# A change to a kernel

A Trainium2 kernel in Tile. Each change is traced through the code before it is run; then its result is given, and at the end why.

## The inputs

From the reference program:

~~~python
D_MODEL = 1024
BATCH = 1
SEQ = 1024
DEPTH = 1
ATT_HEAD_DIM = 64
ATT_HEADS = (D_MODEL // 2) // ATT_HEAD_DIM
ATT_W = ATT_HEADS * ATT_HEAD_DIM
IDX_HEADS = 4
IDX_DIM = 64
TOPK_MAX = 256
Q_BLOCK = 128
HG_KDIM = 128
HG_VDIM = 128
HG_HEADS = (D_MODEL // 2) // HG_VDIM
HG_W = HG_HEADS * HG_VDIM
HG_CHUNK = 64
MIX_W = ATT_W + HG_W
D_FF = 4 * D_MODEL
ROPE_THETA = 10000.0
ALPHA = (2.0 * DEPTH) ** 0.25
BETA = (8.0 * DEPTH) ** -0.25
LN_EPS = 1e-5
RMS_EPS = 1e-6
SPLIT_SIZES = (ATT_W, ATT_W, ATT_W,
               IDX_HEADS * IDX_DIM, IDX_DIM, IDX_HEADS,
               HG_HEADS * HG_KDIM, HG_HEADS * HG_KDIM,
               HG_W, HG_W)
N_IN_COLS = sum(SPLIT_SIZES)
kernel_name = "hymba_dsa_hgrn2_deepnorm"
_drawn_inputs = setup_inputs
def setup_inputs(seed: int = 0) -> dict:
    key = jax.random.key(seed)
    ks = jax.random.split(key, 12)
    f32 = jnp.float32
    x = jax.random.normal(ks[0], (BATCH, SEQ, D_MODEL), f32)
    w_in = jax.random.normal(ks[1], (DEPTH, D_MODEL, N_IN_COLS), f32) * D_MODEL ** -0.5
    w_o = jax.random.normal(ks[2], (DEPTH, MIX_W, D_MODEL), f32) * (MIX_W ** -0.5 * BETA)
    lb_logits = jax.random.normal(ks[3], (DEPTH + 1, HG_HEADS, HG_KDIM), f32) * 0.5
    hg_norm_g = 1.0 + 0.02 * jax.random.normal(ks[4], (DEPTH, HG_HEADS, HG_VDIM), f32)
    ln1_g = 1.0 + 0.02 * jax.random.normal(ks[5], (DEPTH, D_MODEL), f32)
    ln1_b = 0.02 * jax.random.normal(ks[6], (DEPTH, D_MODEL), f32)
    w_up = jax.random.normal(ks[7], (DEPTH, D_MODEL, D_FF), f32) * D_MODEL ** -0.5
    w_down = jax.random.normal(ks[8], (DEPTH, D_FF, D_MODEL), f32) * (D_FF ** -0.5 * BETA)
    ln2_g = 1.0 + 0.02 * jax.random.normal(ks[9], (DEPTH, D_MODEL), f32)
    ln2_b = 0.02 * jax.random.normal(ks[10], (DEPTH, D_MODEL), f32)
    return {"x": x, "w_in": w_in, "w_o": w_o, "lb_logits": lb_logits, "hg_norm_g": hg_norm_g,
            "ln1_g": ln1_g, "ln1_b": ln1_b, "w_up": w_up, "w_down": w_down,
            "ln2_g": ln2_g, "ln2_b": ln2_b}
def setup_inputs(seed=0):
    import zlib
    import numpy as np
    out = dict(_drawn_inputs(seed))
    spreads = {}
    factors = {}
    for name, (base, spread) in spreads.items():
        noise = np.random.default_rng([zlib.crc32(name.encode()), seed]).standard_normal(out[name].shape)
        drawn = base * np.exp(spread * noise) if base else spread * noise
        out[name] = __import__('jax').numpy.asarray(drawn.astype(out[name].dtype))
    for name, factor in factors.items():
        out[name] = (out[name] * factor).astype(out[name].dtype)
    return out
~~~

## The kernel

This version passes the check below.

~~~python
from contextlib import ExitStack
import concourse.bass as bass
import concourse.tile as tile
from concourse import mybir
from concourse._compat import with_exitstack
F32 = mybir.dt.float32
F32R = mybir.dt.float32r
I32 = mybir.dt.int32
U8 = mybir.dt.uint8
I8 = mybir.dt.int8
F16 = mybir.dt.float16
AF = mybir.ActivationFunctionType
OP = mybir.AluOpType
AX = mybir.AxisListType
PSUM = bass.MemoryType.PSUM
DRAM = bass.MemoryType.DRAM
S = 1024
DM = 1024
P = 128
NT = S // P
NK = DM // P
H = 8
HD = 64
IH = 4
GH = 4
DFF = 4096
TOPK = 256
ALPHA = 2.0 ** 0.25
LN_EPS = 1e-5
RMS_EPS = 1e-6
NEG = -1.0e30
OUTCAST = -1.0e38
HUGE = 3.0e38
CQ, CK, CV, CI, CHQ, CHF, CHI, CHG = 0, 512, 1024, 1536, 1860, 2372, 2884, 3396
NI = 324
TC = {"schedule_with_timeline_sim": True}
@with_exitstack
def layer(ctx, tc, x, w_in, w_o, lb_logits, hg_norm_g, ln1_g, ln1_b, w_up, w_down, ln2_g, ln2_b,
          rope_tab, turn_tab, ident_c, causal_c, level_c, block_c, out, probe=None):
    nc = tc.nc
    PE, ACT, DVE, POOL = nc.tensor, nc.scalar, nc.vector, nc.gpsimd
    def dma(dst, src):
        return nc.sync.dma_start(dst, src)
    def rows(ap, c0, c1, k0, nk):
        return ap[k0 * P:(k0 + nk) * P, c0:c1].rearrange("(a p) n -> p a n", p=P)
    def spread(ap, n):
        return bass.AP(tensor=ap.tensor, offset=ap.offset, ap=[[0, P], [1, n]])
    w_in, w_o, w_up, w_down, x = w_in[0], w_o[0], w_up[0], w_down[0], x[0]
    out = out[0]
    base = ctx.enter_context(tc.tile_pool(name="base", bufs=1))
    psum = ctx.enter_context(tc.tile_pool(name="psum", bufs=1, space=PSUM))
    dram = ctx.enter_context(tc.tile_pool(name="dram", bufs=1, space=DRAM))
    def bank(tag, bufs, shape=(P, 512), name="ps"):
        return psum.tile(list(shape), F32, name=name, tag=tag, bufs=bufs)
    def mm_bank(shape=(P, 512)):
        return bank("mm", 4, shape)
    def tr_bank(shape=(P, 4, P)):
        return bank("tr", 2, shape)
    def ou_bank(shape=(P, 512)):
        return bank("ou", 2, shape)
    ident = base.tile([P, P], F32, name="ident")
    dma(ident, ident_c)
    def xt_tile():
        return base.tile([P, 4, NK, P], F32R, name="xt", tag="xt", bufs=4)
    def split_out(hi, lo, src, eng=None):
        first = ACT.activation(hi, src, AF.Copy)
        (eng or DVE).tensor_tensor(lo, src, hi.bitcast(F32), op=OP.subtract)
        return first
    def behind(a, b):
        tc.add_manual_dep(a.ins, b.ins.name, mybir.DependencyInfo(
            mybir.DependencyClass.Sync, mybir.DependencyReason.DATA), reason="order of the work")
    lo_count = [0]
    def weight(srcs, shape, pool_every=2, after=None, halves=False, pool=None):
        raw = (pool or base).tile([P] + shape, F32, name="wraw", tag="wraw", bufs=4 if pool else 2)
        off = 0
        for s in srcs:
            n = s.shape[-1]
            if len(shape) == 2:
                dma(raw[:, :, off:off + n], s)
            else:
                dma(raw[:, off:off + n], s)
            off += n
        w = base.tile([P, 2] + shape, F32R, name="w", tag="w", bufs=5)
        lo_count[0] += 1
        eng = POOL if pool_every and lo_count[0] % pool_every == 0 else DVE
        if halves:
            for a in range(shape[0]):
                hi, lo = [w[:, i, a].rearrange("p (x h d) -> p x h d", x=2, d=32) for i in range(2)]
                split_out(hi, lo, raw[:, a].rearrange("p (h x d) -> p x h d", x=2, d=32), eng)
            return w
        hi = split_out(w[:, 0], w[:, 1], raw, eng)
        if after is not None:
            behind(hi, after)
        return w
    def mm3(ps, ah, al, bh, bl, first, last):
        PE.matmul(ps, ah, bh, start=first, stop=False)
        PE.matmul(ps, ah, bl, start=False, stop=False)
        PE.matmul(ps, al, bh, start=False, stop=last)
    XH = [xt_tile(), xt_tile()]
    XL = [xt_tile(), xt_tile()]
    es_s = ctx.enter_context(ExitStack())
    s_pool = es_s.enter_context(tc.tile_pool(name="s_pool", bufs=1, reuse_waits="tile"))
    score = [s_pool.tile([P, P * (3 + j)], F32, name=f"score{j}") for j in range(6)]
    causal = s_pool.tile([P, 2 * P], F32, name="causal")
    es_t = ctx.enter_context(ExitStack())
    tk = es_t.enter_context(tc.tile_pool(name="tk", bufs=1, reuse_waits="tile"))
    es_a0 = ctx.enter_context(ExitStack())
    a0 = es_a0.enter_context(tc.tile_pool(name="a0", bufs=1, reuse_waits="tile"))
    cs = a0.tile([P, NT, 3, 32], F32, name="cs")
    es_x = ctx.enter_context(ExitStack())
    xp = es_x.enter_context(tc.tile_pool(name="xp", bufs=1, reuse_waits="tile", side="right"))
    es_k = ctx.enter_context(ExitStack())
    def turn_x(t):
        xn = xp.tile([P, DM], F32, name="xn", bufs=5)
        dma(xn, x[t * P:(t + 1) * P, :])
        for g in range(2):
            ps = tr_bank()
            for i in range(4):
                PE.transpose(ps[:, i], xn[:, (4 * g + i) * P:(4 * g + i + 1) * P], ident)
            split_out(XH[t // 4][:, t % 4, 4 * g:4 * g + 4, :], XL[t // 4][:, t % 4, 4 * g:4 * g + 4, :], ps)
    def in_weights(segs, pool_every=1, pool=None):
        n = sum(b - a for a, b in segs)
        return [weight([rows(w_in, a, b, 2 * kp, 2) for a, b in segs], [2, n], pool_every, pool=pool) for kp in range(4)]
    def natural(segs, evac, ws=None):
        n = sum(b - a for a, b in segs)
        ws = ws or in_weights(segs)
        for pr in range(4):
            ps = [mm_bank((P, n)) for _ in range(2)]
            for k in range(NK):
                w = ws[k // 2]
                for i in range(2):
                    t = 2 * pr + i
                    mm3(ps[i], XH[t // 4][:, t % 4, k, :], XL[t // 4][:, t % 4, k, :],
                        w[:, 0, k % 2, :], w[:, 1, k % 2, :], k == 0, k == NK - 1)
            for i in range(2):
                evac(2 * pr + i, ps[i])
            yield
    def turned(c0, dst):
        ws = [weight([rows(w_in, c0, c0 + 512, 2 * kp, 2)], [2, 512], 1, halves=True) for kp in range(4)]
        for g in range(2):
            for i in range(2):
                ps = [mm_bank() for _ in range(2)]
                for k in range(NK):
                    w = ws[k // 2]
                    for b in range(2):
                        sl = slice((2 * b + g) * P, (2 * b + g + 1) * P)
                        mm3(ps[b].rearrange("p (t n) -> p t n", t=4), w[:, 0, k % 2, sl], w[:, 1, k % 2, sl],
                            XH[i][:, :, k, :], XL[i][:, :, k, :], k == 0, k == NK - 1)
                n = slice(i * 512, (i + 1) * 512)
                for b in range(2):
                    u = kq.tile([P, 512], F32, name="ru", bufs=2)
                    v = kq.tile([P, 512], F32, name="rv", bufs=2)
                    DVE.tensor_tensor(u, ps[b], tab[:, 0, n], op=OP.mult)
                    DVE.tensor_tensor(v, ps[1 - b], tab[:, 1, n], op=OP.mult)
                    POOL.tensor_tensor(u, u, v, op=OP.add if b else OP.subtract)
                    parts = kq.tile([P, 2, 512], F32R, name="rparts", bufs=2)
                    split_out(parts[:, 0], parts[:, 1], u)
                    for j in range(2):
                        dma(dst[j, 4 * g:4 * g + 4, b, :, n], parts[:, j].bitcast(F32))
                yield
    def transposed(segs, evac):
        ws = [weight([rows(w_in, a, b, 2 * kp, 2) for a, b in segs], [2, 512], 1) for kp in range(4)]
        for c in range(4):
            ps = [mm_bank() for _ in range(2)]
            for k in range(NK):
                w = ws[k // 2]
                sl = slice(c * P, (c + 1) * P)
                for i in range(2):
                    mm3(ps[i].rearrange("p (t n) -> p t n", t=4), w[:, 0, k % 2, sl], w[:, 1, k % 2, sl],
                        XH[i][:, :, k, :], XL[i][:, :, k, :], k == 0, k == NK - 1)
            for i in range(2):
                evac(c, i, ps[i])
            yield
    first, irs = [], {}
    iqs = ikh = ikl = iw = None
    def idx_evac(t, ps):
        nonlocal iqs, ikh, ikl, iw
        pv = ps[:, :320].rearrange("p (h b d) -> p h b d", h=5, b=2)
        t1 = a0.tile([P, 5, 2, 32], F32, name="rope1", bufs=2)
        t2 = a0.tile([P, 5, 2, 32], F32, name="rope2", bufs=2)
        DVE.tensor_tensor(t1, pv, cs[:, t, 0:1, :].unsqueeze(1).to_broadcast([P, 5, 2, 32]), op=OP.mult)
        for b in range(2):
            DVE.tensor_tensor(t2[:, :, b, :], pv[:, :, 1 - b, :], cs[:, t, 1 + b:2 + b, :].to_broadcast([P, 5, 32]),
                              op=OP.mult)
        if t == 0:
            iqs = a0.tile([P, IH, 768], F32R, name="iqs")
            ikh = a0.tile([P, S], F32R, name="ikh")
            ikl = a0.tile([P, S], F32R, name="ikl")
            iw = a0.tile([P, NT, IH], F32, name="iw")
        rr = a0.tile([P, 5, 2, HD], F32, name="ir", bufs=4)
        for i, eng in enumerate((DVE, POOL)):
            eng.tensor_tensor(rr[:, :, i].rearrange("p h (b d) -> p h b d", b=2), t1, t2, op=OP.add)
        rr = rr.rearrange("p h i d -> p h (i d)")
        first.append(ACT.activation(iw[:, t, :], ps[:, 320:324], AF.Copy, scale=0.0625))
        irs[t] = rr
    def turn_idx(t):
        rr, sl = irs.pop(t), slice(t * P, (t + 1) * P)
        tp = tr_bank((P, P))
        PE.transpose(tp, rr[:, 4], ident)
        split_out(ikh[:, sl], ikl[:, sl], tp)
        if t >= 2:
            sq = slice((t - 2) * P, (t - 1) * P)
            tp = tr_bank()
            for h in range(IH):
                PE.transpose(tp[:, h], rr[:, h], ident)
            ACT.activation(iqs[:, :, sq], tp, AF.Copy)
            DVE.tensor_tensor(iqs[64:, :, sq], tp[64:], iqs[64:, :, sq].bitcast(F32), op=OP.subtract)
    turn_x(0)
    turn_x(1)
    ws = in_weights([(CI, CI + NI)], 2, xp)
    dma(cs, rope_tab)
    ig = natural([(CI, CI + NI)], idx_evac, ws)
    for pr in range(4):
        if pr < 3:
            turn_x(2 * pr + 2)
            turn_x(2 * pr + 3)
        next(ig)
        if pr:
            turn_idx(2 * pr - 2)
            turn_idx(2 * pr - 1)
    es_x.close()
    kq = es_k.enter_context(tc.tile_pool(name="kq", bufs=1, reuse_waits="tile", side="right"))
    tab = kq.tile([P, 2, S], F32, name="tab")
    behind(dma(tab, turn_tab), first[5])
    behind(dma(causal, causal_c), first[7])
    def logits():
        turn_idx(6)
        turn_idx(7)
        for j in range(6):
            t = j + 2
            W = P * (t + 1)
            for h in range(IH):
                for c0 in range(0, W, 512):
                    n = min(512, W - c0)
                    ps = ou_bank()
                    PE.matmul(ps[:, :n], iqs[:, h, j * P:(j + 1) * P], ikh[:, c0:c0 + n], start=True, stop=False)
                    PE.matmul(ps[:, :n], iqs[:, h, j * P:(j + 1) * P], ikl[:, c0:c0 + n], start=False, stop=True)
                    sl = slice(c0, c0 + n)
                    r = kq.tile([P, 512], F32, name="relu", bufs=2)
                    ACT.activation(r[:, :n], ps[:, :n], AF.Relu)
                    if h == 0:
                        DVE.tensor_scalar(score[j][:, sl], r[:, :n], iw[:, t, h:h + 1], None, op0=OP.mult)
                    else:
                        DVE.scalar_tensor_tensor(score[j][:, sl], r[:, :n], iw[:, t, h:h + 1], score[j][:, sl],
                                                 op0=OP.mult, op1=OP.add)
                yield
            POOL.affine_select(score[j][:, t * P:], score[j][:, t * P:], pattern=[[-1, P]], compare_op=OP.is_ge,
                               fill=OUTCAST, base=0, channel_multiplier=1)
    qd = dram.tile([2, H, 2, 32, S], F32, name="qd")
    kd = dram.tile([2, H, 2, 32, S], F32, name="kd")
    vd = dram.tile([S, 512], F32, name="vd")
    NB = 4
    junk = tk.tile([P, S], U8, name="junk")
    equal = tk.tile([P, S], F16, name="equal")
    pos = tk.tile([P, S], F16, name="pos")
    thr = tk.tile([P, 6], F32, name="thr")
    rest = tk.tile([P, 6], F32, name="rest")
    wide = [P * (3 + j) for j in range(6)]
    def reach(j, at, op, res):
        DVE.tensor_scalar(junk[:, :wide[j]], score[j], at, 0.0, op0=op, op1=OP.add, accum_out=res)
    def topk_counts():
        cnt = tk.tile([P, NB], F32, name="cnt")
        cand = tk.tile([P, NB], I32, name="cand")
        acc = tk.tile([P, NB], I32, name="acc")
        cur = thr[:, :NB].bitcast(I32)
        for j in range(NB):
            reach(j, 0.0, OP.is_ge, cnt[:, j:j + 1])
        DVE.tensor_scalar(cur, cnt, float(TOPK), -1.0, op0=OP.is_lt, op1=OP.mult)
        yield
        for b in range(30, -1, -1):
            DVE.tensor_scalar(cand, cur, 1 << b, None, op0=OP.bitwise_xor)
            for j in range(NB):
                reach(j, cand[:, j:j + 1].bitcast(F32), OP.is_ge, cnt[:, j:j + 1])
            DVE.tensor_scalar(acc, cnt, float(TOPK), None, op0=OP.is_ge)
            DVE.copy_predicated(cur, acc, cand)
            yield
    def topk_signs():
        n = 6 - NB
        sjunk = tk.tile([P, S], I8, name="sjunk")
        cnt = tk.tile([P, n], F32, name="scnt")
        cand = tk.tile([P, n], I32, name="scand")
        cur = tk.tile([P, n], I32, name="scur")
        acc = tk.tile([P, n], I32, name="sacc")
        need = tk.tile([P, n], F32, name="need")
        for j in range(n):
            DVE.memset(need[:, j:j + 1], float(2 * TOPK - wide[NB + j]))
        def signs(bias):
            for j in range(n):
                ACT.activation(sjunk[:, :wide[NB + j]], score[NB + j], AF.Sign,
                               bias=0.0 if bias is None else bias[:, j:j + 1], scale=1.0,
                               accum_out=cnt[:, j:j + 1])
        signs(None)
        DVE.tensor_tensor(cnt, cnt, need, op=OP.is_lt)
        DVE.tensor_scalar(cur, cnt, -1.0, None, op0=OP.mult)
        DVE.tensor_scalar(cur, cur, -(1 << 31), None, op0=OP.bitwise_xor)
        yield
        for b in range(30, -1, -1):
            DVE.tensor_scalar(cand, cur, 1 << b, None, op0=OP.bitwise_xor)
            signs(cand.bitcast(F32))
            DVE.tensor_tensor(acc, cnt, need, op=OP.is_ge)
            DVE.copy_predicated(cur, acc, cand)
            yield
        t = thr[:, NB:]
        DVE.tensor_scalar(t.bitcast(I32), cur, -(1 << 31), None, op0=OP.bitwise_xor)
        least = tk.tile([P, n], F32, name="least")
        for j in range(n):
            w = wide[NB + j]
            reach(NB + j, t[:, j:j + 1], OP.is_gt, cnt[:, j:j + 1])
            for c in range(0, w, 512):
                hide = tk.tile([P, 512], F32, name="hide")[:, :min(512, w - c)]
                sc = score[NB + j][:, c:min(w, c + 512)]
                DVE.tensor_scalar(hide, sc, t[:, j:j + 1], HUGE, op0=OP.is_le, op1=OP.mult)
                DVE.tensor_tensor_reduce(hide, hide, sc, 1.0, least[:, j:j + 1] if c else HUGE, op0=OP.add,
                                         op1=OP.min, accum_out=least[:, j:j + 1])
            yield
        DVE.tensor_scalar(acc, cnt, float(TOPK), None, op0=OP.is_ge)
        DVE.copy_predicated(t, acc, least)
        yield
    def select(js):
        for j in js:
            w = wide[j]
            reach(j, thr[:, j:j + 1], OP.is_gt, rest[:, j:j + 1])
            DVE.tensor_scalar(rest[:, j:j + 1], rest[:, j:j + 1], -1.0, float(TOPK), op0=OP.mult, op1=OP.add)
            DVE.tensor_scalar(equal[:, :w], score[j], thr[:, j:j + 1], None, op0=OP.is_equal)
            DVE.tensor_tensor_scan(pos[:, :w], equal[:, :w], equal[:, :w], 0.0, op0=OP.add, op1=OP.max)
            DVE.scalar_tensor_tensor(equal[:, :w], pos[:, :w], rest[:, j:j + 1], equal[:, :w], op0=OP.is_le,
                                     op1=OP.mult)
            DVE.scalar_tensor_tensor(score[j], score[j], thr[:, j:j + 1], equal[:, :w], op0=OP.is_gt, op1=OP.add)
            DVE.tensor_scalar(score[j], score[j], -1.0, -NEG, op0=OP.add, op1=OP.mult)
            yield
    def topk_a():
        yield from topk_counts()
        yield from select(range(NB))
    def topk_b():
        yield from topk_signs()
        yield from select(range(NB, 6))
    level = block = normg = lbs = oml = None
    def hgrn_consts():
        nonlocal level, block, normg, lbs, oml
        level = a1.tile([P, 5, 32], U8, name="level")
        levelf = a1.tile([P, 5, 32], F32, name="levelf")
        dma(levelf, level_c)
        DVE.tensor_copy(level, levelf)
        block = a1.tile([P, 32], F32, name="block")
        dma(block, block_c)
        normg = a1.tile([P, 512], F32, name="normg")
        dma(normg, spread(hg_norm_g, 512))
        lbs = a1.tile([P, 2, GH], F32, name="lbs")
        oml = a1.tile([P, GH], F32, name="oml")
        raw = a1.tile([8, P], F32, name="lbraw")
        dma(raw, lb_logits.rearrange("r h k -> (r h) k"))
        ps = tr_bank((P, 8))
        PE.transpose(ps, raw, ident[:8, :8])
        e = a1.tile([P, 2, GH], F32, name="lbe")
        m = a1.tile([P, GH], F32, name="lbm")
        ACT.activation(e.rearrange("p r h -> p (r h)"), ps, AF.Copy)
        DVE.tensor_tensor(m, e[:, 0], e[:, 1], op=OP.max)
        DVE.tensor_tensor(e, e, m.unsqueeze(1).to_broadcast([P, 2, GH]), op=OP.subtract)
        ACT.activation(e, e, AF.Exp)
        DVE.tensor_tensor(m, e[:, 0], e[:, 1], op=OP.add)
        DVE.reciprocal(m, m)
        DVE.tensor_tensor(lbs[:, 0], e[:, 0], m, op=OP.mult)
        DVE.tensor_scalar(oml, lbs[:, 0], -1.0, 1.0, op0=OP.mult, op1=OP.add)
    def hi_evac(t, ps):
        ACT.activation(HI[:, t, :], ps, AF.Copy)
    hgp = {}
    def hgrn_evac(pair):
        def evac(c, half, ps):
            h = 2 * pair + c // 2
            if c % 2 == 0:
                q = a1.tile([P, 4, P], F32, name="hgq", bufs=5)
                ACT.activation(q.rearrange("p c n -> p (c n)"), ps, AF.Copy)
                hgp[h, half, "q"] = q
            else:
                f = a1.tile([P, 512], F32, name="hgf", bufs=3)
                ACT.activation(f, ps, AF.Sigmoid)
                POOL.tensor_scalar(f, f, oml[:, h:h + 1], lbs[:, 0, h:h + 1], op0=OP.mult, op1=OP.add)
                hgp[h, half, "f"] = f
        return evac
    state = {}
    def rms_scale(ss, n, eps):
        POOL.tensor_scalar(ss, ss, 1.0 / n, eps, op0=OP.mult, op1=OP.add)
        POOL.tensor_tensor(ss, ss, mhalf[:, :1].to_broadcast(list(ss.shape)), op=OP.pow)
    mhalf = base.tile([P, 1], F32, name="mhalf")
    POOL.memset(mhalf, -0.5)
    def hgrn_unit(h, half):
        hg_bank = tr_bank if h % 2 else ou_bank
        q, f = hgp.pop((h, half, "q")), hgp.pop((h, half, "f"))
        kk = a1.tile([P, 4, P], F32, name="hgk", bufs=4)
        kf = kk.rearrange("p c n -> p (c n)")
        qf = q.rearrange("p c n -> p (c n)")
        tot = a1.tile([P, 512], F32, name="hgt", bufs=4)
        A = hgA[half]
        D = a1.tile([P, 4, 32], F32, name="hgD", bufs=4)
        POOL.tensor_scalar(kf, f, -1.0, 1.0, op0=OP.mult, op1=OP.add)
        hs = slice(h * P, (h + 1) * P)
        T, off = [f], 0
        for li in range(7):
            n = 256 >> li
            t2 = T[-1].rearrange("p (b two) -> p b two", two=2)
            T.append(tot[:, off:off + n])
            POOL.tensor_tensor(T[-1], t2[:, :, 0], t2[:, :, 1], op=OP.mult)
            off += n
        def blocks(m, n, at, by):
            lv = hg_bank((P, 4, n))
            for c in range(4):
                for i in at:
                    PE.matmul(lv[i:i + m, c], kk[:, c, i:i + m], q[:, c, i + by:i + by + n], start=True, stop=True)
            return lv
        lv = blocks(32, 32, range(0, P, 32), 0)
        DVE.tensor_tensor(qf, qf, f, op=OP.mult)
        DVE.tensor_tensor(D, lv, block.unsqueeze(1).to_broadcast([P, 4, 32]), op=OP.mult)
        yield
        for li in range(7):
            m = 1 << li
            nb = 256 // m
            if li < 5:
                lv = blocks(32, 32, range(0, P, 32), 0)
            else:
                lv = blocks(m, m, range(0, P, 2 * m), m)
            t2 = T[li].rearrange("p (b two) -> p b two", two=2)
            qv = qf.rearrange("p (b two m) -> p b two m", two=2, m=m)
            kv = kf.rearrange("p (b two m) -> p b two m", two=2, m=m)
            DVE.tensor_tensor(qv[:, :, 1, :], qv[:, :, 1, :], t2[:, :, 0:1].to_broadcast([P, nb, m]), op=OP.mult)
            DVE.tensor_tensor(kv[:, :, 0, :], kv[:, :, 0, :], t2[:, :, 1:2].to_broadcast([P, nb, m]), op=OP.mult)
            if li < 5:
                DVE.copy_predicated(D, level[:, li:li + 1, :].to_broadcast([P, 4, 32]), lv)
            if li == 4:
                for i in range(0, P, 32):
                    POOL.tensor_copy(A[i:i + 32, :, i:i + 32], D[i:i + 32])
            if li > 4:
                for i in range(0, P, 2 * m):
                    ACT.activation(A[i:i + m, :, i + m:i + 2 * m], lv[i:i + m], AF.Copy)
            yield
        T = T[-1]
        tp = hg_bank((P, 4, P))
        for c in range(4):
            PE.transpose(tp[:, c], kk[:, c], ident)
        kt = a1.tile([P, 4, P], F32, name="hgkt", bufs=1)
        ACT.activation(kt, tp, AF.Copy)
        U = hg_bank((P, 4, P))
        nu = 4 if half == 0 else 3
        for c in range(nu):
            PE.matmul(U[:, c], kt[:, c], HI[:, 4 * half + c, hs], start=True, stop=True)
        st = []
        for c in range(4):
            st.append(state.get(h))
            if c < nu:
                s = a1.tile([P, P], F32, name="hgst", bufs=9)
                if state.get(h) is None:
                    DVE.tensor_copy(s, U[:, c])
                else:
                    DVE.scalar_tensor_tensor(s, state[h], T[:, c:c + 1], U[:, c], op0=OP.mult, op1=OP.add)
                state[h] = s
        yield
        o = hg_bank((P, 4, P))
        for c in range(4):
            PE.matmul(o[:, c], A[:, c], HI[:, 4 * half + c, hs], start=True, stop=st[c] is None)
            if st[c] is not None:
                PE.matmul(o[:, c], q[:, c], st[c], start=False, stop=True)
        ss = a1.tile([P, 4], F32, name="hgss", bufs=4)
        for c in range(4):
            sq = a1.tile([P, P], F32, name="hgsq", bufs=2)
            ACT.activation(sq, o[:, c], AF.Square, accum_out=ss[:, c:c + 1])
        rms_scale(ss, P, RMS_EPS)
        for c in range(4):
            DVE.scalar_tensor_tensor(HI[:, 4 * half + c, hs], o[:, c], ss[:, c:c + 1], normg[:, hs],
                                     op0=OP.mult, op1=OP.mult)
        yield
    def hgrn():
        live = []
        for n in range(25):
            if n % 5 == 0 and n // 5 < GH:
                live.append(zip(hgrn_unit(n // 5, 0), hgrn_unit(n // 5, 1)))
            for u in live:
                next(u, None)
            yield
    def v_evac(t, ps):
        r = a1.tile([P, 512], F32, name="vr", bufs=1)
        ACT.activation(r, ps, AF.Copy)
        dma(vd[t * P:(t + 1) * P, :], r)
    def gates(pair, pool, **kw):
        c0 = CHG + 256 * pair
        ws = [weight([rows(w_in, c0, c0 + 256, 4 * kp, 4)], [4, 256], 1) for kp in range(2)]
        for q in range(4):
            ps = [mm_bank((P, 256)) for _ in range(2)]
            for k in range(NK):
                w = ws[k // 4]
                for i in range(2):
                    t = 2 * q + i
                    mm3(ps[i], XH[t // 4][:, t % 4, k, :], XL[t // 4][:, t % 4, k, :],
                        w[:, 0, k % 4, :], w[:, 1, k % 4, :], k == 0, k == NK - 1)
            for i in range(2):
                hv = HI[:, 2 * q + i, 256 * pair:256 * pair + 256]
                g = pool.tile([P, 256], F32, name="gate", bufs=2, **kw)
                ACT.activation(g, ps[i], AF.Sigmoid)
                DVE.tensor_tensor(g, g, ps[i], op=OP.mult)
                POOL.tensor_tensor(hv, hv, g, op=OP.mult)
            yield
    def hgrn_cols(pair):
        return [(c + h * P, c + (h + 1) * P) for h in (2 * pair, 2 * pair + 1) for c in (CHQ, CHF)]
    groups = {1: lambda: turned(CK, kd), 5: lambda: turned(CQ, qd),
              9: lambda: natural([(CHI, CHI + 512)], hi_evac),
              13: lambda: transposed(hgrn_cols(0), hgrn_evac(0)),
              17: lambda: transposed(hgrn_cols(1), hgrn_evac(1)),
              21: lambda: natural([(CV, CV + 512)], v_evac),
              25: lambda: gates(0, a1)}
    def even(gen, a, b, n):
        return gen, {at: n * (at - a) // (b - a) for at in range(a + 1, b + 1)}, b
    side = [even(logits(), 0, 2, 25), even(topk_a(), 2, 18, 36), even(topk_b(), 2, 22, 38),
            (hgrn(), {15: 4, 16: 5, 17: 9, 18: 10, 19: 14, 20: 15, 21: 21, 22: 25}, 22)]
    done = [0] * len(side)
    for at in range(1, 29):
        if at in groups:
            g = groups[at]()
        if at == 9:
            es_k.close()
            es_a0.close()
            es_h = ctx.enter_context(ExitStack())
            h_pool = es_h.enter_context(tc.tile_pool(name="h_pool", bufs=1, reuse_waits="tile", side="right"))
            HI = h_pool.tile([P, NT, 512], F32, name="HI")
            es_a1 = ctx.enter_context(ExitStack())
            a1 = es_a1.enter_context(tc.tile_pool(name="a1", bufs=1, reuse_waits="tile"))
            hgA = [a1.tile([P, 4, P], F32, name=f"hgA{i}") for i in range(2)]
            for i in range(2):
                POOL.memset(hgA[i], 0.0)
            hgrn_consts()
        next(g, None)
        for i, (gen, upto, end) in enumerate(side):
            while done[i] < upto.get(at, 0):
                next(gen, None)
                done[i] += 1
            if at == end:
                for _ in gen:
                    pass
        if probe and "score" in probe and at == 2:
            for j in range(6):
                dma(probe["score"][j * P:(j + 1) * P, :P * (3 + j)], score[j])
    if probe and "hgo" in probe:
        for t in range(NT):
            dma(probe["hgo"][t * P:(t + 1) * P, :], HI[:, t, :])
    if probe and "bias" in probe:
        for j in range(6):
            dma(probe["bias"][j * P:(j + 1) * P, :P * (3 + j)], score[j])
    g1 = gates(1, base, tag="wraw")
    next(g1)
    es_a1.close()
    es_t.close()
    MH, ML = [None] * 2, [None] * 2
    def turn_hg():
        for t in range(NT):
            if t % 4 == 0:
                MH[t // 4], ML[t // 4] = xt_tile(), xt_tile()
            ps = tr_bank()
            for i in range(4):
                PE.transpose(ps[:, i], HI[:, t, i * P:(i + 1) * P], ident)
            split_out(MH[t // 4][:, t % 4, 4:, :], ML[t // 4][:, t % 4, 4:, :], ps)
            yield
    es_b = ctx.enter_context(ExitStack())
    qp = es_b.enter_context(tc.tile_pool(name="qp", bufs=1, reuse_waits="tile"))
    bp = es_b.enter_context(tc.tile_pool(name="bp", bufs=1, reuse_waits="tile"))
    scale = HD ** -0.5
    PT, LAG, FT = 8, 2, 5
    pairs, probs, parts = {}, {}, {}
    def fetch(hp, after=None):
        qs = qp.tile([P, 2, S], F32R, name="qs", bufs=2)
        for j in range(2):
            dma(qs[j * HD:(j + 1) * HD].bitcast(F32), qd[j, 2 * hp:2 * hp + 2].rearrange("h x d s -> (x d) h s"))
        ks = []
        for hh in range(2):
            ks.append(base.tile([P, 2, S], F32R, name="ks", tag="w", bufs=5))
            for r in range(2):
                d = dma(ks[hh][r * HD:(r + 1) * HD].bitcast(F32), kd[:, 2 * hp + hh].rearrange("j x d s -> (x d) j s"))
                if after is not None:
                    behind(d, after)
        va = bq.tile([P, NT, P], F32, name="va", bufs=2) if hp else bp.tile([P, NT, P], F32, name="va0")
        dma(va, vd[:, hp * P:(hp + 1) * P].rearrange("(t p) n -> p t n", p=P))
        pairs[hp] = {"ks": ks, "qs": qs, "va": va}
    def scores(hp, t):
        ks, qs = pairs[hp]["ks"], pairs[hp]["qs"]
        W = P * (t + 1)
        mask = causal[:, P:] if t == 0 else causal if t == 1 else score[t - 2]
        cuts = 1 if W <= 512 else 2
        n = W // cuts
        if "sums" not in pairs[hp]:
            pairs[hp]["sums"] = bp.tile([P, NT, 2], F32, name="sums", bufs=2)
        sums = pairs[hp]["sums"][:, t]
        mx = bp.tile([P, 2, 2], F32, name="mx", bufs=4)
        nm = bp.tile([P, 2], F32, name="nm", bufs=4)
        pr = [bp.tile([P, S], F32, name="pr", bufs=4) if t > 3 else bp.tile([P, 512], F32, name="prs", bufs=4)
              for _ in range(2)]
        for hh in range(2):
            for ci in range(cuts):
                c = slice(ci * n, (ci + 1) * n)
                ps = mm_bank()
                PE.matmul(ps[:, :n], qs[:, hh, t * P:(t + 1) * P], ks[hh][:, 0, c], start=True, stop=False)
                PE.matmul(ps[:, :n], qs[:, hh, t * P:(t + 1) * P], ks[hh][:, 1, c], start=False, stop=True)
                DVE.tensor_tensor_reduce(pr[hh][:, c], ps[:, :n], mask[:, c], 1.0, mx[:, 0, hh:hh + 1] if ci else -HUGE,
                                         op0=OP.add, op1=OP.max, accum_out=mx[:, ci, hh:hh + 1])
        POOL.tensor_scalar(nm, mx[:, cuts - 1], -scale, None, op0=OP.mult)
        for hh in range(2):
            pairs[hp]["last"] = ACT.activation(pr[hh][:, :W], pr[hh][:, :W], AF.Exp, bias=nm[:, hh:hh + 1],
                                               scale=scale, accum_out=sums[:, hh:hh + 1])
        probs[hp, t] = pr
    def turn(hp, m, c):
        parts[hp, m, c] = []
        for hh in range(2):
            pt = bp.tile([P, 2, 2, P], F32, name="pt", bufs=PT)
            tp = tr_bank((P, 2, 2, P))
            n = 4 if c < m else 3
            for i in range(2):
                for g in range(2 * c, 2 * c + 2 if c < m or i else 2 * c + 1):
                    PE.transpose(tp[:, g % 2, i], probs[hp, 2 * m + i][hh][:, g * P:(g + 1) * P], ident)
            if c < m:
                cp = [(pt.rearrange("p g t n -> p (g t n)"), tp.rearrange("p g t n -> p (g t n)"))]
            else:
                cp = [(pt[:, 0], tp[:, 0]), (pt[:, 1, 1], tp[:, 1, 1])]
            for d, u in cp:
                if hh:
                    ACT.activation(d, u, AF.Copy)
                else:
                    DVE.tensor_copy(d, u)
            parts[hp, m, c].append(pt)
    def gather(n, hp, m, c):
        half, i = divmod(2 * m, 4)
        if c == 0 and i == 0:
            pairs[hp]["o", half] = ou_bank((P, 4, P))
        o, va, pt = pairs[hp]["o", half], pairs[hp]["va"], parts.pop((hp, m, c))
        for g in (0, 1) if c < m else (1, 0):
            for hh in range(2):
                sl = slice(hh * HD, (hh + 1) * HD)
                lhs = va[:, 2 * c + g, sl]
                if m == 0:
                    if g == 1:
                        PE.matmul(o[sl, i], va[:, 0, sl], pt[hh][:, 0, 0], start=True, stop=True)
                    PE.matmul(o[sl, i + 1], lhs, pt[hh][:, g, 1], start=g == 1, stop=g == 0)
                elif c < m or g == 0:
                    PE.matmul(o[sl, i:i + 2], lhs, pt[hh][:, g], start=c == 0 and g == 0, stop=c == m)
                else:
                    PE.matmul(o[sl, i + 1], lhs, pt[hh][:, 1, 1], start=False, stop=False)
        if c == m and i == 2:
            sums = pairs[hp]["sums"][:, 4 * half:4 * half + 4]
            wide = bq.tile([P, 4, 2, HD], F32, name="wide", bufs=2)
            DVE.reciprocal(sums, sums)
            POOL.tensor_copy(wide, sums.unsqueeze(3).to_broadcast([P, 4, 2, HD]))
            late.append((n, hp, half, o, wide))
    late = []
    def normalise(due, hp, half, o, wide):
        ps = tr_bank()
        for i in range(4):
            PE.matmul(ps[:, i], wide[:, i].rearrange("p h d -> p (h d)"), ident, start=True, stop=True)
        r = bq.tile([P, 4, P], F32, name="recip", bufs=2)
        ACT.activation(r, ps, AF.Copy)
        DVE.tensor_tensor(r, o, r, op=OP.mult)
        split_out(MH[half][:, :, hp, :], ML[half][:, :, hp, :], r, POOL)
    units = [(hp, m) for hp in range(H // 2) for m in (0, 2, 1, 3)]
    plan, before = [], []
    for u, (hp, m) in enumerate(units):
        turns = [("turn", hp, m, c) for c in range(m + 1)]
        plan += [("scores", hp, 2 * m)] + before[:int(len(before) * 0)]
        plan += [("scores", hp, 2 * m + 1)] + before[int(len(before) * 0):]
        before = turns
    plan += before
    turned_ = [p for p in plan if p[0] == "turn"]
    fetch(0)
    hgt = turn_hg()
    next(g1)
    nt = ns = 0
    for n, (kind, hp, *u) in enumerate(plan):
        if kind == "scores":
            scores(hp, *u)
            if ns < 4:
                next(hgt)
                next(hgt)
            if ns < 2:
                next(g1)
            if ns == 4:
                for _ in hgt:
                    pass
                es_h.close()
                bq = es_b.enter_context(tc.tile_pool(name="bq", bufs=1, reuse_waits="tile", side="right"))
            if (ns == 4 or ns > 8 and u[0] == FT) and hp < 3:
                fetch(hp + 1, pairs[hp]["last"])
            ns += 1
        else:
            turn(hp, *u)
            nt += 1
            if nt > LAG:
                gather(nt, *turned_[nt - 1 - LAG][1:])
                if late and late[0][0] + 2 <= nt:
                    normalise(*late.pop(0))
    for p in turned_[nt - LAG:]:
        gather(nt, *p[1:])
    for u in late:
        normalise(*u)
    last = pairs[3]["last"]
    es_b.close()
    es_s.close()
    fp = ctx.enter_context(tc.tile_pool(name="fp", bufs=1, reuse_waits="tile"))
    ACC = fp.tile([P, NT, DM], F32, name="ACC")
    def ln_consts(g, b):
        gt = fp.tile([P, DM], F32, name="lng")
        bt = fp.tile([P, DM], F32, name="lnb")
        dma(gt, spread(g, DM))
        dma(bt, spread(b, DM))
        return gt, bt
    def layer_norm(t, gb, cuts, engs, then=None):
        st = fp.tile([P, 2, 6], F32, name="bst", bufs=2)
        mv = fp.tile([P, 2], F32, name="bmv", bufs=2)
        for i in range(2):
            DVE.bn_stats(st[:, i], ACC[:, t, i * 512:(i + 1) * 512])
        DVE.bn_aggr(mv, st)
        rms_scale(mv[:, 1:2], 1, LN_EPS)
        ranges = [slice(i * DM // cuts, (i + 1) * DM // cuts) for i in range(cuts)]
        for c in ranges:
            DVE.scalar_tensor_tensor(ACC[:, t, c], ACC[:, t, c], mv[:, 0:1], gb[0][:, c], op0=OP.subtract, op1=OP.mult)
        for c, eng in zip(ranges, engs):
            if eng is DVE:
                DVE.scalar_tensor_tensor(ACC[:, t, c], ACC[:, t, c], mv[:, 1:2], gb[1][:, c], op0=OP.mult, op1=OP.add)
            else:
                ACT.mul(ACC[:, t, c], ACC[:, t, c], mv[:, 1:2])
                POOL.tensor_tensor(ACC[:, t, c], ACC[:, t, c], gb[1][:, c], op=OP.add)
            if then:
                then(c)
    ln1 = ln_consts(ln1_g, ln1_b)
    NH, NL = [None] * 2, [None] * 2
    def turn_x1(half, ts):
        if NH[half] is None:
            NH[half], NL[half] = xt_tile(), xt_tile()
        for t in ts:
            for g in range(2):
                ps = tr_bank()
                for i in range(4):
                    PE.transpose(ps[:, i], ACC[:, 4 * half + t, (4 * g + i) * P:(4 * g + i + 1) * P], ident)
                split_out(NH[half][:, t, 4 * g:4 * g + 4, :], NL[half][:, t, 4 * g:4 * g + 4, :], ps)
    for half in range(2):
        cs_ = slice(half * 512, half * 512 + 512)
        ws = [weight([rows(w_o, half * 512, half * 512 + 512, 2 * kp, 2)], [2, 512], 1, after=last) for kp in range(4)]
        for prt in range(4):
            ps = [mm_bank() for _ in range(2)]
            for k in range(NK):
                for i in range(2):
                    t = 2 * prt + i
                    mm3(ps[i], MH[t // 4][:, t % 4, k, :], ML[t // 4][:, t % 4, k, :],
                        ws[k // 2][:, 0, k % 2, :], ws[k // 2][:, 1, k % 2, :], k == 0, k == NK - 1)
            for i in range(2):
                t = 2 * prt + i
                xr = fp.tile([P, 512], F32, name="xr", bufs=3)
                dma(xr, x[t * P:(t + 1) * P, cs_])
                DVE.scalar_tensor_tensor(ACC[:, t, cs_], xr, ALPHA, ps[i], op0=OP.mult, op1=OP.add)
                if half == 1:
                    layer_norm(t, ln1, 1, [POOL])
            if half == 1 and prt in (1, 2):
                turn_x1(0, (2 * prt - 2, 2 * prt - 1))
    if probe and "x1" in probe:
        for t in range(NT):
            dma(probe["x1"][t * P:(t + 1) * P, :], ACC[:, t])
    ln2 = ln_consts(ln2_g, ln2_b)
    ND = DFF // P
    CH = 2
    NC = ND // CH
    wus, wds, hs_ = {}, {}, {}
    def up_weights(c):
        wus[c] = [weight([w_up[:, (c * CH + d) * P:(c * CH + d + 1) * P].rearrange("(a p) n -> p a n", p=P)],
                         [NK, P]) for d in range(CH)]
    def down_weights(c):
        wds[c] = [weight([w_down[(c * CH + d) * P:(c * CH + d + 1) * P, :]], [DM]) for d in range(CH)]
    def up(c, half):
        for d in range(CH):
            ps = ou_bank()
            for k in range(NK):
                mm3(ps.rearrange("p (t n) -> p t n", t=4), wus[c][d][:, 0, k], wus[c][d][:, 1, k],
                    NH[half][:, :, k, :], NL[half][:, :, k, :], k == 0, k == NK - 1)
            r = fp.tile([P, 512], F32, name="r", bufs=2)
            ACT.activation(r, ps, AF.Relu)
            h2 = fp.tile([P, 512], F32, name="h2", bufs=2)
            POOL.tensor_tensor(h2, r, r, op=OP.mult)
            ht = fp.tile([P, 2, 512], F32R, name="ht", bufs=8)
            split_out(ht[:, 0], ht[:, 1], h2)
            hs_[c, half, d] = ht
    def down(cs):
        for t in range(NT):
            for g in range(2):
                gs = slice(g * 512, (g + 1) * 512)
                ts = slice((t % 4) * P, (t % 4 + 1) * P)
                ps = mm_bank()
                cd = [(c, d) for c in cs for d in range(CH)]
                for c, d in cd:
                    ht = hs_[c, t // 4, d]
                    mm3(ps, ht[:, 0, ts], ht[:, 1, ts], wds[c][d][:, 0, gs], wds[c][d][:, 1, gs],
                        (c, d) == cd[0], (c, d) == cd[-1])
                if cs[0] == 0:
                    DVE.scalar_tensor_tensor(ACC[:, t, gs], ACC[:, t, gs], ALPHA, ps, op0=OP.mult, op1=OP.add)
                else:
                    DVE.tensor_tensor(ACC[:, t, gs], ACC[:, t, gs], ps, op=OP.add)
            if cs[-1] == NC - 1:
                layer_norm(t, ln2, *((2, [DVE, POOL]) if t == NT - 1 else (1, [POOL])),
                           lambda c: dma(out[t * P:(t + 1) * P, c], ACC[:, t, c]))
    for c in range(NC):
        up_weights(c)
        down_weights(c)
        for half in range(2):
            up(c, half)
            if c == 0 and half == 0:
                turn_x1(1, range(4))
        if c == NC - 1:
            down([c - 1, c])
        elif c < NC - 2:
            down([c])
_INS = ["x", "w_in", "w_o", "lb_logits", "hg_norm_g", "ln1_g", "ln1_b", "w_up", "w_down", "ln2_g", "ln2_b"]
def _tables():
    import numpy as np
    half = HD // 2
    inv = np.power(np.float32(10000.0), -np.arange(half, dtype=np.float32) / np.float32(half)).astype(np.float32)
    ang = (np.arange(S, dtype=np.float32)[:, None] * inv[None, :]).astype(np.float32)
    cos, sin = np.cos(ang).astype(np.float32), np.sin(ang).astype(np.float32)
    tab = np.stack([cos, -sin, sin], 1).reshape(NT, P, 3, half).transpose(1, 0, 2, 3)
    causal = np.zeros((P, 2 * P), np.float32)
    causal[:, P:] = np.where(np.arange(P)[None, :] <= np.arange(P)[:, None], 0.0, NEG)
    level = np.zeros((P, 5, 32), np.float32)
    s, t = np.arange(P)[:, None] % 32, np.arange(32)[None, :]
    for i in range(5):
        m = 1 << i
        level[:, i] = (s // (2 * m) == t // (2 * m)) & ((s // m) % 2 == 0) & ((t // m) % 2 == 1)
    turn = np.stack([np.tile(cos.T, (4, 1)), np.tile(sin.T, (4, 1))], 1)
    return {"rope_tab": np.ascontiguousarray(tab), "turn_tab": turn, "ident_c": np.eye(P, dtype=np.float32),
            "causal_c": causal, "level_c": level,
            "block_c": (s == t).astype(np.float32)}
def kernel(**inputs):
    import numpy as np
    import concourse.bacc as bacc
    from concourse.bass_utils import run_bass_kernel_spmd
    nc = bacc.Bacc("TRN2", target_bir_lowering=False, num_devices=1)
    arrays, args = {}, []
    for name, a in [(n, inputs[n]) for n in _INS] + list(_tables().items()):
        a = np.ascontiguousarray(a)
        arrays[f"in_{name}_dram"] = a
        args.append(nc.dram_tensor(f"in_{name}_dram", a.shape, mybir.dt.from_np(a.dtype), kind="ExternalInput").ap())
    out = nc.dram_tensor("out_0_dram", (1, S, DM), F32, kind="ExternalOutput").ap()
    with tile.TileContext(nc, **TC) as tc:
        layer(tc, *args, out)
    r = run_bass_kernel_spmd(nc, [arrays], core_ids=[0])
    return r.results[0]["out_0_dram"]
~~~

## The check

Each version is built for the chip and then run in the instruction-level simulator with its race detector on. The run must end, and the outputs must be finite and agree with the reference within bounds. A version can fail by a data race, a semaphore race, a deadlock, NaN or inf, wrong values, a read of memory that it has not written, or a refusal by the build. The simulator fills memory that was never written with NaN and refuses most reads of bytes that still belong to an earlier tile. Tile gives a tile its slot at its first write; tiles of one tag take their slots in the order in which the code first writes them, while other ready work may be reordered; a deadlock over slots is found when the kernel is built.

## Change 1, to the kernel above

~~~diff
--- before.py
+++ after.py
@@ -560,10 +560,11 @@
     qp = es_b.enter_context(tc.tile_pool(name="qp", bufs=1, reuse_waits="tile"))
     bp = es_b.enter_context(tc.tile_pool(name="bp", bufs=1, reuse_waits="tile"))
     scale = HD ** -0.5
-    PT, LAG, FT = 8, 2, 5
+    PB = (6, 3)
+    PT, LAG, FT = 6, 1, 5
     pairs, probs, parts = {}, {}, {}
     def fetch(hp, after=None):
-        qs = qp.tile([P, 2, S], F32R, name="qs", bufs=2)
+        qs = bq.tile([P, 2, S], F32R, name="qs1") if hp % 2 else qp.tile([P, 2, S], F32R, name="qs")
         for j in range(2):
             dma(qs[j * HD:(j + 1) * HD].bitcast(F32), qd[j, 2 * hp:2 * hp + 2].rearrange("h x d s -> (x d) h s"))
         ks = []
@@ -587,7 +588,7 @@
         sums = pairs[hp]["sums"][:, t]
         mx = bp.tile([P, 2, 2], F32, name="mx", bufs=4)
         nm = bp.tile([P, 2], F32, name="nm", bufs=4)
-        pr = [bp.tile([P, S], F32, name="pr", bufs=4) if t > 3 else bp.tile([P, 512], F32, name="prs", bufs=4)
+        pr = [bp.tile([P, S], F32, name="pr", bufs=PB[0]) if t > 3 else bp.tile([P, 512], F32, name="prs", bufs=PB[1])
               for _ in range(2)]
         for hh in range(2):
             for ci in range(cuts):
@@ -640,7 +641,7 @@
                     PE.matmul(o[sl, i + 1], lhs, pt[hh][:, 1, 1], start=False, stop=False)
         if c == m and i == 2:
             sums = pairs[hp]["sums"][:, 4 * half:4 * half + 4]
-            wide = bq.tile([P, 4, 2, HD], F32, name="wide", bufs=2)
+            wide = bq.tile([P, 4, 2, HD], F32, name="wide")
             DVE.reciprocal(sums, sums)
             POOL.tensor_copy(wide, sums.unsqueeze(3).to_broadcast([P, 4, 2, HD]))
             late.append((n, hp, half, o, wide))
@@ -649,7 +650,7 @@
         ps = tr_bank()
         for i in range(4):
             PE.matmul(ps[:, i], wide[:, i].rearrange("p h d -> p (h d)"), ident, start=True, stop=True)
-        r = bq.tile([P, 4, P], F32, name="recip", bufs=2)
+        r = bq.tile([P, 4, P], F32, name="recip")
         ACT.activation(r, ps, AF.Copy)
         DVE.tensor_tensor(r, o, r, op=OP.mult)
         split_out(MH[half][:, :, hp, :], ML[half][:, :, hp, :], r, POOL)
@@ -657,8 +658,8 @@
     plan, before = [], []
     for u, (hp, m) in enumerate(units):
         turns = [("turn", hp, m, c) for c in range(m + 1)]
-        plan += [("scores", hp, 2 * m)] + before[:int(len(before) * 0)]
-        plan += [("scores", hp, 2 * m + 1)] + before[int(len(before) * 0):]
+        plan += [("scores", hp, 2 * m)] + before[:len(before) // 2]
+        plan += [("scores", hp, 2 * m + 1)] + before[len(before) // 2:]
         before = turns
     plan += before
     turned_ = [p for p in plan if p[0] == "turn"]
~~~

### Trace

1. The diff in order.
 - Constants: `PB = (6, 3)` is new. `PT` goes 8 to 6 (slots of `pt`) and `LAG` 2 to 1.
 - `fetch`: odd `hp` takes `qs1` from `bq`, one slot. Even `hp` takes `qs` from `qp`, one slot instead of two.
 - `scores`: tag `pr` goes from 4 slots to 6, tag `prs` from 4 to 3.
 - `gather` and `normalise`: `wide` and `recip` drop to one slot each.
 - `plan`: the turns of the previous unit are split, half after each of the two scores. Before, all of them followed the first score.

2. Is `bq` bound when `fetch` names it? `fetch(0)` is even and takes `qp`. The scores run t = 0, 1, 4, 5, 2, 3, 6, 7 per pair, so `ns == 4` is scores(0, 2). There `bq = es_b.enter_context(...)` runs just before `fetch(1)`. The name exists, and `qs1` is written by the two DMAs of `fetch` before the scores of pair 1.

3. Does one slot per parity hold the queries? `fetch(2)` comes at ns = 11, scores(1, 5), after all scores of pair 0 are emitted. `fetch(3)` comes at scores(2, 5), after all of pair 1. The DMA can wait for readers already issued, and those readers need nothing of the new tile. This closes.

4. Space per partition. `qs` in `qp`: 16 to 8 KiB. `bp`: `pr` +8, `prs` -2, `pt` -4, so +2. `bq`: `qs1` +8, `wide` -2, `recip` -2, so +4. The net change once both sides are live is -2 KiB, and while `h_pool` is still on the right the left side is 6 KiB smaller. No refusal for space follows.

5. The new plan for pair 0, by hand.
 - m=0: scores 0, scores 1.
 - m=2, one turn pending (1 // 2 = 0): scores 4, scores 5, turn(0,0).
 - m=1, three pending: scores 2, turn(2,0), scores 3, turn(2,1), turn(2,2).
 - m=3, two pending: scores 6, turn(1,0), scores 7, turn(1,1).
 Every turn still follows both scores of its unit, so `probs[hp, 2 * m + i]` is always present when read.

6. `pt` with 6 slots: each turn takes two, and `gather` trails by one turn. Three turns' worth of tiles cover the one waiting and the one being built. The final loop `turned_[nt - LAG:]` gathers the one remaining turn. No part is dropped.

7. `wide` and `recip` with one slot. A `late` entry is normalised at `late[0][0] + 2 <= nt`. Entries arise at the last turn of m=1 and of m=3. In each pair m=1's last turn is followed by m=3's four turns, then by m=0 and m=2 of the next pair before another entry. The first is normalised after two more turns, before the next `wide` is written. One slot suffices.

8. `prs` with three slots, first trip. Scores t=0 takes tiles 1 and 2, scores t=1 takes 3 and 4. Tile 4 needs a released slot, while the turn that reads tile 1 is written later. Is that already a cycle? The only reader of tile 1 in `turn(0, 0, 0)` is the transpose g=0, i=0 of hh=0. It needs only the exp of t=0 and a `tr` bank, not t=1. Work that is ready may move ahead, so this transpose can run, tile 1 is released and tile 4 gets its slot. No cycle is forced here.

9. Second trip, m=1. Tiles 1 to 4 are all released by turn(0,0). Scores t=2 takes tiles 5 (hh=0) and 6 (hh=1). Scores t=3 takes tile 7 for hh=0, and tile 8 for hh=1 has no free slot. Its first write is `DVE.tensor_tensor_reduce(pr[hh][:, c], ...)`. Which of 5, 6, 7 can be released without it?
 - Tile 7 is read by the exp of t=3, which takes `bias=nm`. `nm` comes from `POOL.tensor_scalar(nm, mx[:, cuts - 1], ...)`, which reads both columns of `mx`. The hh=1 column is the `accum_out` of the reduce that writes tile 8. Tile 7 is stuck.
 - Tile 5 is read by turn(1,0) at g = 0, 1 and by turn(1,1), where c == m and i=0 gives `range(2, 3)`, g=2. So its last reader writes the bank of turn(1,1), hh=0.
 - Tile 6 is read last by turn(1,1), hh=1, later still.

10. Can the transpose of tile 5 at g=2 run early, as in step 8? It is the first write of a third `tr` bank after those of turn(1,0) hh=0 and turn(1,0) hh=1. `tr_bank` has 2 slots, and tiles of the tag are first written in code order. The bank of turn(1,0) hh=0 can be started from tile 5, but its i=1 half transposes `probs[0, 3][0]`, that is tile 7 after its exp. Its evacuation to `pt` waits for that half. The bank of hh=1 likewise needs `probs[0, 3][1]`, tile 8. Neither bank can be released.

11. The loop closes. Tile 8's slot waits for the release of tile 5 (or 6). That waits for a transpose in turn(1,1), which waits for a `tr` slot. That slot waits for the copy out of turn(1,0), which waits for the exp of t=3. The exp waits for `nm`, then `mx` of hh=1, then the reduce that writes tile 8. No reordering breaks it, as every link is a data dependence, a slot count or the code order of first writes within a tag. With four `prs` slots in the earlier version, tile 8 had its own slot.

12. `pr` with six slots, for comparison: t=4 and t=5 take four, t=6 takes two more, and t=7 takes slots freed by turn(2,·), emitted before scores 6. This tag is sound.

13. Weighing. The names, the space, the queries, `pt`, `wide`, `recip` and the `pr` tag close. The `prs` tag with three slots forms a cycle at scores(0, 3) on every schedule. It concerns slots, so the build should find it before anything runs. The forecast is a deadlock.

Verdict before the run: it deadlocks (chance of passing: 3 in 100).

### Result

The version deadlocked.

~~~text
DeadlockException: Deadlock detected!
Tile wraw_6595 (needed by I-6596, InstDMACopy from kernel.py::43) is waiting for a slot of tag 'wraw' (without tag= or offset=, a tile's tag is its name) of pool 'base' (bufs=2); all of that tag's slots are held by wraw_6585, wraw_6590.
Tile qs1_5896 (needed by I-5897, InstDMACopy from kernel.py::43) is waiting for a slot of tag 'qs1' (without tag= or offset=, a tile's tag is its name) of pool 'bq' (bufs=1); all of that tag's slots are held by qs1_5194.
Tile va_5905 (needed by I-5906, InstDMACopy from kernel.py::43) is waiting for a slot of tag 'va' (without tag= or offset=, a tile's tag is its name) of pool 'bq' (bufs=2); all of that tag's slots are held by va_5203, va_5531.
Tile prs_5229 (needed by I-5237, InstCustomDveAnt from kernel.py::599) is waiting for a slot of tag 'prs' (without tag= or offset=, a tile's tag is its name) of pool 'bp' (bufs=3); all of that tag's slots are held by prs_5177, prs_5178, prs_5228.
Tile ps_5343 (needed by I-5344, InstMatmult from kernel.py::614) is waiting for a slot of tag 'tr' of pool 'psum' (bufs=2); all of that tag's slots are held by ps_5302, ps_5309.
Tile ps_5423 (needed by I-5424, InstMatmult from kernel.py::597) is waiting for a slot of tag 'mm' of pool 'psum' (bufs=4); all of that tag's slots are held by ps_5234, ps_5365, ps_5369, ps_5419.
If the tiles on a line above must be live at the same time, raise bufs= for their tag or give some of them another tag.
  line 841, in kernel: with tile.TileContext(nc, **TC) as tc:
~~~

## Trying a fix

Steps 9 to 11 found this fault. prs_5229 is tile 8, for scores(0, 3), hh=1; prs_5177, prs_5178 and prs_5228 are tiles 5 to 7 in the three slots. ps_5343 waits on `tr`, both of whose banks are held. Tile 8 needs its own slot.

~~~diff
--- before.py
+++ after.py
@@ -561,5 +561,5 @@
     bp = es_b.enter_context(tc.tile_pool(name="bp", bufs=1, reuse_waits="tile"))
     scale = HD ** -0.5
-    PB = (6, 3)
+    PB = (6, 4)
     PT, LAG, FT = 6, 1, 5
     pairs, probs, parts = {}, {}, {}
~~~

With four `prs` slots, both scores of a short unit fit, and the short unit before it has had all its turns written. The slot adds 2 KiB, so the net against the passing kernel becomes 0 KiB with `bq` live and -4 KiB before. Fewer `pt`, `wide`, `recip` slots and `LAG` 1 still close by order. `fetch(3)` asks for `va` before pair 1's last gather is written, but that gather needs nothing of it. A hidden second cycle is the remaining risk. Chance of passing: 90 in 100.

The patched version passed the check.

The run confirms that a fourth `prs` slot cures the fault and that no hidden cycle followed, in the simulator and not on a chip. The patch adds no order. It gives up the cut of `prs` from 4 slots to 3; the rest of the change stays, proven only together. An untried place is `nm`: computed per head, it would free the hh=0 exp from the hh=1 reduce. The tries recount correctly.

## Why change 1 failed

The deciding rule comes from the code and the message: both tiles of t=2 stay live until turn(0, 1, 1), whose banks come behind those that need t=3. So scores(0, 3) needs four `prs` slots. The kernel before the change had `bufs=4` on `prs`, which protected these lines. The `wraw`, `qs1`, `va` and `mm` lines are likely the jam spreading from it.

On a chip. The build stops while the instructions are being ordered, so no program exists and nothing reaches a chip.

The trace in hindsight. The forecast of a deadlock was right, and steps 9 to 11 decided it. The patched version bears them out: a fourth `prs` slot alone let it pass.

Step 7 is false: "then by m=0 and m=2 of the next pair before another entry". m=3's last turn makes its own entry, four turns after that of m=1; the next follows six turns later (1 + 3 + 2). Normalising two turns on still precedes each, so one slot suffices as concluded, and the patched version passed with it.

The doubt of step 8 is settled: the ordering got past scores(0, 1). Steps 4 and 12 recount correctly.

Step 1 is false where it says that all the turns followed the first score before the change: `before[:int(len(before) * 0)]` is empty, so they all followed the second. The forecast does not rest on this.

To carry over. When `bufs` of a tag is cut, count the tiles live between a pair's first write and its last transpose. Check whether that last read sits behind a PSUM tag whose slots wait on the tile that lacks a slot.
